# Moving the low-half weight splits of the neighbourhood-attention input projections from VectorE to GpSimd

A Trainium2 kernel in raw Bass, reviewed for correctness before it was run.

## The reference

~~~python
import math
import jax, jax.numpy as jnp
from jax import lax
import numpy as np
D_MODEL = 1024
BATCH = 1
SEQ = 512
DEPTH = 2
GRID_W = 64
CTX_LEN = 256
N_EVEN = (DEPTH + 1) // 2
N_ODD = DEPTH // 2
EPS = 1e-6
NA_HEADS = 8
NA_HEAD_DIM = 64
D_A = NA_HEADS * NA_HEAD_DIM
NA_WIN_H_MAX = 8
NA_WIN_W = 16
D_B = 512
CONV_WIDTH = 31
D_IN_AB = 3 * D_A + 2 * D_B
ML_HEADS = 8
ML_QK_DIM = 64
ML_V_DIM = 128
D_CQK = ML_HEADS * ML_QK_DIM
D_CV = ML_HEADS * ML_V_DIM
ML_SHORT_CONV = 5
ML_CHUNK = 128
D_IN_C = 2 * D_CQK + 2 * D_CV + 4 * ML_HEADS
ROPE_BASE = 10000.0
D_FF = ((math.ceil(8 * D_MODEL / 3) + 255) // 256) * 256
kernel_name = 'hybrid_na_conformer_mlstm_dit_block'
def rms_norm(x, g):
    xf = x.astype(jnp.float32)
    y = xf * lax.rsqrt(jnp.mean(xf * xf, axis=-1, keepdims=True) + EPS)
    return (y * g.astype(jnp.float32)).astype(x.dtype)
def layer_norm(x, g, b):
    xf = x.astype(jnp.float32)
    mu = jnp.mean(xf, axis=-1, keepdims=True)
    var = jnp.mean(jnp.square(xf - mu), axis=-1, keepdims=True)
    y = (xf - mu) * lax.rsqrt(var + EPS)
    return (y * g.astype(jnp.float32) + b.astype(jnp.float32)).astype(x.dtype)
def modulate(x, g, shift, scale):
    return rms_norm(x, g) * (1 + scale) + shift
def depthwise_conv(x, w, b):
    width = w.shape[0]
    pad = width // 2
    y = lax.conv_general_dilated(x, w[:, None, :].astype(x.dtype), window_strides=(1,),
                                 padding=[(pad, width - 1 - pad)],
                                 dimension_numbers=('NWC', 'WIO', 'NWC'),
                                 feature_group_count=x.shape[-1])
    return y + b
def rope_1d(xa, pos):
    nf = xa.shape[-1] // 2
    inv = ROPE_BASE ** (-jnp.arange(nf, dtype=jnp.float32) / nf)
    ang = pos.astype(jnp.float32)[:, None] * inv[None, :]
    cos = jnp.cos(ang)[None, :, None, :]
    sin = jnp.sin(ang)[None, :, None, :]
    x1 = xa[..., :nf].astype(jnp.float32)
    x2 = xa[..., nf:].astype(jnp.float32)
    return jnp.concatenate([x1 * cos - x2 * sin, x1 * sin + x2 * cos], axis=-1).astype(xa.dtype)
def axial_rope(x, row_pos, col_pos):
    half = x.shape[-1] // 2
    return jnp.concatenate([rope_1d(x[..., :half], row_pos), rope_1d(x[..., half:], col_pos)], axis=-1)
def swiglu(h, w_gate, w_up, w_down):
    return (jax.nn.silu(h @ w_gate) * (h @ w_up)) @ w_down
def neighbourhood_attention(q, k, v, k_ctx, v_ctx, rpb):
    B, T, H, dh = q.shape
    rows = T // GRID_W
    win_h = min(NA_WIN_H_MAX, rows)
    n_loc = win_h * NA_WIN_W
    qg = q.reshape(B, rows, GRID_W, H, dh)
    kg = k.reshape(B, rows, GRID_W, H, dh)
    vg = v.reshape(B, rows, GRID_W, H, dh)
    col = jnp.arange(GRID_W)
    c0 = jnp.clip(col - NA_WIN_W // 2, 0, GRID_W - NA_WIN_W)
    col_idx = c0[:, None] + jnp.arange(NA_WIN_W)[None, :]
    col_rel = col_idx - col[:, None] + (NA_WIN_W - 1)
    rpb_cols = rpb[:, :, col_rel]
    def row_block(r):
        r0 = jnp.clip(r - win_h // 2, 0, rows - win_h)
        q_r = lax.dynamic_index_in_dim(qg, r, axis=1, keepdims=False)
        k_rows = lax.dynamic_slice_in_dim(kg, r0, win_h, axis=1)
        v_rows = lax.dynamic_slice_in_dim(vg, r0, win_h, axis=1)
        k_win = k_rows[:, :, col_idx]
        v_win = v_rows[:, :, col_idx]
        s_loc = jnp.einsum('bchd,bacwhd->bhcaw', q_r, k_win).astype(jnp.float32)
        row_rel = r0 + jnp.arange(win_h) - r + (NA_WIN_H_MAX - 1)
        bias = jnp.take(rpb_cols, row_rel, axis=1).transpose(0, 2, 1, 3)
        s_loc = (s_loc + bias[None].astype(jnp.float32)).reshape(B, H, GRID_W, n_loc)
        s_ctx = jnp.einsum('bchd,bnhd->bhcn', q_r, k_ctx).astype(jnp.float32)
        p = jax.nn.softmax(jnp.concatenate([s_loc, s_ctx], axis=-1), axis=-1).astype(v.dtype)
        p_loc = p[..., :n_loc].reshape(B, H, GRID_W, win_h, NA_WIN_W)
        p_ctx = p[..., n_loc:]
        return (jnp.einsum('bhcaw,bacwhd->bchd', p_loc, v_win)
                + jnp.einsum('bhcn,bnhd->bchd', p_ctx, v_ctx))
    o = lax.map(row_block, jnp.arange(rows))
    return o.transpose(1, 0, 2, 3, 4).reshape(B, T, H * dh)
def na_conv_mixer(h_lat, h_ctx, w_in, q_g, k_g, rpb, conv_w, conv_b, ln_g, ln_b, w_out, ctx_out):
    def project(h):
        B, T, _ = h.shape
        q, k, v, u, gt = jnp.split(h @ w_in, [D_A, 2 * D_A, 3 * D_A, 3 * D_A + D_B], axis=-1)
        heads = lambda a: a.reshape(B, T, NA_HEADS, NA_HEAD_DIM)
        q = rms_norm(heads(q), q_g) * NA_HEAD_DIM ** -0.5
        k = rms_norm(heads(k), k_g)
        return q, k, heads(v), u * jax.nn.sigmoid(gt)
    def conv_module(glu):
        y = depthwise_conv(glu, conv_w, conv_b)
        return jax.nn.silu(layer_norm(y, ln_g, ln_b))
    qc, kc, vc, glu_c = project(h_ctx)
    ql, kl, vl, glu_l = project(h_lat)
    att_lat = neighbourhood_attention(ql, kl, vl, kc, vc, rpb)
    out_lat = jnp.concatenate([att_lat, conv_module(glu_l)], axis=-1) @ w_out
    out_ctx = None
    if ctx_out:
        B, N = qc.shape[:2]
        s = jnp.einsum('bnhd,bmhd->bhnm', qc, kc).astype(jnp.float32)
        p = jax.nn.softmax(s, axis=-1).astype(vc.dtype)
        att_c = jnp.einsum('bhnm,bmhd->bnhd', p, vc).reshape(B, N, D_A)
        out_ctx = jnp.concatenate([att_c, conv_module(glu_c)], axis=-1) @ w_out
    return out_lat, out_ctx
def mlstm_chunkwise(q, k, v, ig, lf, state, return_h):
    B, H, T, dk = q.shape
    L = min(ML_CHUNK, T)
    nc = T // L
    def chunks(a):
        a = a.astype(jnp.float32).reshape(a.shape[:2] + (nc, L) + a.shape[3:])
        return jnp.moveaxis(a, 2, 0)
    causal = jnp.tril(jnp.ones((L, L), dtype=bool))
    def step(carry, xs):
        S, n, m = carry
        qc, kc, vc, igc, lfc = xs
        b = jnp.cumsum(lfc, axis=-1)
        b_end = b[..., -1]
        w_end = b_end[..., None] - b + igc
        m_new = jnp.maximum(b_end + m, jnp.max(w_end, axis=-1))
        decay = jnp.exp(b_end + m - m_new)
        wk = jnp.exp(w_end - m_new[..., None])
        S_new = decay[..., None, None] * S + jnp.einsum('bhl,bhlk,bhlv->bhkv', wk, kc, vc)
        n_new = decay[..., None] * n + jnp.einsum('bhl,bhlk->bhk', wk, kc)
        if not return_h:
            return (S_new, n_new, m_new), None
        g = b + m[..., None]
        dmat = jnp.where(causal, b[..., :, None] - b[..., None, :] + igc[..., None, :], -jnp.inf)
        m_q = jnp.maximum(g, jnp.max(dmat, axis=-1))
        p = jnp.exp(dmat - m_q[..., None]) * jnp.einsum('bhik,bhjk->bhij', qc, kc)
        inter = jnp.exp(g - m_q)
        num = inter[..., None] * jnp.einsum('bhik,bhkv->bhiv', qc, S) + jnp.einsum('bhij,bhjv->bhiv', p, vc)
        den = inter * jnp.einsum('bhik,bhk->bhi', qc, n) + jnp.sum(p, axis=-1)
        h = num / jnp.maximum(jnp.abs(den), jnp.exp(-m_q))[..., None]
        return (S_new, n_new, m_new), h
    carry, h = lax.scan(step, state, (chunks(q), chunks(k), chunks(v), chunks(ig), chunks(lf)))
    if return_h:
        h = jnp.moveaxis(h, 0, 2).reshape(B, H, T, -1)
    return h, carry
def mlstm_mixer(h_lat, h_ctx, w_in, conv_w, conv_b, gate_b, norm_g, w_out, row_pos, col_pos, ctx_out):
    def project(h, use_rope):
        B, T, _ = h.shape
        qk, v, o, gates = jnp.split(h @ w_in, [2 * D_CQK, 2 * D_CQK + D_CV, 2 * D_CQK + 2 * D_CV], axis=-1)
        qk = jax.nn.silu(depthwise_conv(qk, conv_w, conv_b))
        q, k = jnp.split(qk, 2, axis=-1)
        q = q.reshape(B, T, ML_HEADS, ML_QK_DIM) * ML_QK_DIM ** -0.5
        k = k.reshape(B, T, ML_HEADS, ML_QK_DIM)
        if use_rope:
            q = axial_rope(q, row_pos, col_pos)
            k = axial_rope(k, row_pos, col_pos)
        v = v.reshape(B, T, ML_HEADS, ML_V_DIM)
        heads = lambda a: jnp.transpose(a, (0, 2, 1, 3))
        g = jnp.transpose(gates.astype(jnp.float32) + gate_b.astype(jnp.float32), (0, 2, 1))
        ig_f, ig_b, fg_f, fg_b = jnp.split(g, 4, axis=1)
        return (heads(q), heads(k), heads(v), o, ig_f, ig_b,
                jax.nn.log_sigmoid(fg_f), jax.nn.log_sigmoid(fg_b))
    rev = lambda a: jnp.flip(a, axis=2)
    qc, kc, vc, oc, igf_c, igb_c, lff_c, lfb_c = project(h_ctx, False)
    ql, kl, vl, ol, igf_l, igb_l, lff_l, lfb_l = project(h_lat, True)
    B, H = ql.shape[:2]
    zero = (jnp.zeros((B, H, ML_QK_DIM, ML_V_DIM), jnp.float32),
            jnp.zeros((B, H, ML_QK_DIM), jnp.float32),
            jnp.zeros((B, H), jnp.float32))
    hcf, st_f = mlstm_chunkwise(qc, kc, vc, igf_c, lff_c, zero, ctx_out)
    hcb, st_b = mlstm_chunkwise(rev(qc), rev(kc), rev(vc), rev(igb_c), rev(lfb_c), zero, ctx_out)
    hlf, _ = mlstm_chunkwise(ql, kl, vl, igf_l, lff_l, st_f, True)
    hlb, _ = mlstm_chunkwise(rev(ql), rev(kl), rev(vl), rev(igb_l), rev(lfb_l), st_b, True)
    def finish(h, o):
        Bh, Hh, T, dv = h.shape
        h = rms_norm(jnp.transpose(h, (0, 2, 1, 3)), norm_g.reshape(Hh, dv)).reshape(Bh, T, Hh * dv)
        return (h.astype(o.dtype) * jax.nn.sigmoid(o)) @ w_out
    out_lat = finish(hlf + rev(hlb), ol)
    out_ctx = finish(hcf + rev(hcb), oc) if ctx_out else None
    return out_lat, out_ctx
def setup_inputs(seed: int = 0) -> dict:
    key = jax.random.key(seed)
    ks = iter(jax.random.split(key, 40))
    nrm = lambda shape, s: jax.random.normal(next(ks), shape, jnp.float32) * s
    D = D_MODEL
    inp = {}
    inp['x'] = nrm((BATCH, SEQ, D), 1.0)
    inp['c'] = nrm((BATCH, D), 1.0)
    inp['ctx'] = nrm((BATCH, CTX_LEN, D), 1.0)
    inp['c_ctx'] = nrm((D,), 1.0)
    inp['ada_w'] = nrm((DEPTH, D, 6 * D), 0.5 * D ** -0.5)
    inp['ada_b'] = nrm((DEPTH, 6 * D), 0.02)
    inp['norm_mix_g'] = 1.0 + nrm((DEPTH, D), 0.02)
    inp['norm_ffn_g'] = 1.0 + nrm((DEPTH, D), 0.02)
    inp['ffn_w_gate'] = nrm((DEPTH, D, D_FF), D ** -0.5)
    inp['ffn_w_up'] = nrm((DEPTH, D, D_FF), D ** -0.5)
    inp['ffn_w_down'] = nrm((DEPTH, D_FF, D), D_FF ** -0.5)
    inp['ab_w_in'] = nrm((N_EVEN, D, D_IN_AB), D ** -0.5)
    inp['na_q_norm_g'] = 1.0 + nrm((N_EVEN, NA_HEAD_DIM), 0.02)
    inp['na_k_norm_g'] = 1.0 + nrm((N_EVEN, NA_HEAD_DIM), 0.02)
    inp['na_rpb'] = nrm((N_EVEN, NA_HEADS, 2 * NA_WIN_H_MAX - 1, 2 * NA_WIN_W - 1), 0.1)
    inp['conv_w'] = nrm((N_EVEN, CONV_WIDTH, D_B), CONV_WIDTH ** -0.5)
    inp['conv_b'] = nrm((N_EVEN, D_B), 0.02)
    inp['conv_ln_g'] = 1.0 + nrm((N_EVEN, D_B), 0.02)
    inp['conv_ln_b'] = nrm((N_EVEN, D_B), 0.02)
    inp['ab_w_out'] = nrm((N_EVEN, D_A + D_B, D), (D_A + D_B) ** -0.5)
    inp['ml_w_in'] = nrm((N_ODD, D, D_IN_C), D ** -0.5)
    inp['ml_conv_w'] = nrm((N_ODD, ML_SHORT_CONV, 2 * D_CQK), ML_SHORT_CONV ** -0.5)
    inp['ml_conv_b'] = nrm((N_ODD, 2 * D_CQK), 0.02)
    inp['ml_gate_b'] = jnp.concatenate([nrm((N_ODD, 2 * ML_HEADS), 0.1),
                                        3.0 + nrm((N_ODD, 2 * ML_HEADS), 0.5)], axis=-1)
    inp['ml_norm_g'] = 1.0 + nrm((N_ODD, D_CV), 0.02)
    inp['ml_w_out'] = nrm((N_ODD, D_CV, D), D_CV ** -0.5)
    return inp
def reference(x, c, ctx, c_ctx, ada_w, ada_b, norm_mix_g, norm_ffn_g, ffn_w_gate, ffn_w_up, ffn_w_down,
              ab_w_in, na_q_norm_g, na_k_norm_g, na_rpb, conv_w, conv_b, conv_ln_g, conv_ln_b, ab_w_out,
              ml_w_in, ml_conv_w, ml_conv_b, ml_gate_b, ml_norm_g, ml_w_out):
    T = x.shape[1]
    t = jnp.arange(T)
    row_pos = t // GRID_W
    col_pos = t % GRID_W
    s_lat = jax.nn.silu(c)
    s_ctx = jax.nn.silu(c_ctx)
    for l in range(DEPTH):
        last = l == DEPTH - 1
        j = l // 2
        mod_lat = (s_lat @ ada_w[l] + ada_b[l])[:, None, :]
        mod_ctx = s_ctx @ ada_w[l] + ada_b[l]
        sh1, sc1, g1, sh2, sc2, g2 = jnp.split(mod_lat, 6, axis=-1)
        csh1, csc1, cg1, csh2, csc2, cg2 = jnp.split(mod_ctx, 6, axis=-1)
        h_lat = modulate(x, norm_mix_g[l], sh1, sc1)
        h_ctx = modulate(ctx, norm_mix_g[l], csh1, csc1)
        if l % 2 == 0:
            out_lat, out_ctx = na_conv_mixer(h_lat, h_ctx, ab_w_in[j], na_q_norm_g[j], na_k_norm_g[j], na_rpb[j],
                                             conv_w[j], conv_b[j], conv_ln_g[j], conv_ln_b[j], ab_w_out[j],
                                             not last)
        else:
            out_lat, out_ctx = mlstm_mixer(h_lat, h_ctx, ml_w_in[j], ml_conv_w[j], ml_conv_b[j], ml_gate_b[j],
                                           ml_norm_g[j], ml_w_out[j], row_pos, col_pos, not last)
        x = x + g1 * out_lat
        x = x + g2 * swiglu(modulate(x, norm_ffn_g[l], sh2, sc2), ffn_w_gate[l], ffn_w_up[l], ffn_w_down[l])
        if not last:
            ctx = ctx + cg1 * out_ctx
            ctx = ctx + cg2 * swiglu(modulate(ctx, norm_ffn_g[l], csh2, csc2),
                                     ffn_w_gate[l], ffn_w_up[l], ffn_w_down[l])
    return x
_drawn_inputs = setup_inputs
def setup_inputs(seed=0):
    import zlib
    import numpy as np
    out = dict(_drawn_inputs(seed))
    spreads = {}
    factors = {'norm_mix_g': 8.0,
     'norm_ffn_g': 6.523,
     'na_q_norm_g': 8.0,
     'na_k_norm_g': 8.0,
     'na_rpb': 8.0,
     'conv_b': 8.0,
     'conv_ln_g': 24.254,
     'conv_ln_b': 25.829,
     'ml_conv_b': 64.0,
     'ml_norm_g': 64.0}
    for name, (base, spread) in spreads.items():
        noise = np.random.default_rng([zlib.crc32(name.encode()), seed]).standard_normal(out[name].shape)
        drawn = base * np.exp(spread * noise) if base else spread * noise
        out[name] = __import__('jax').numpy.asarray(drawn.astype(out[name].dtype))
    for name, factor in factors.items():
        out[name] = (out[name] * factor).astype(out[name].dtype)
    return out
~~~

## The kernel before

This version passed the check below.

Parts that the change does not touch are left out, as marked.

~~~python
import concourse.bass as bass
from concourse import mybir
from contextlib import ExitStack
import numpy as np
D = 1024
KT = D // 128
LAT, CTX = 512, 256
T = LAT + CTX
F = 2816
FT = F // 128
GD_END = 59
GROUPS = ((0, 8), (8, 8), (16, 6))
GRID = 64
ROWS = LAT // GRID
WIN = 16
TAPS = 31
MTAPS = 5
EPS = 1e-6
BIG = 1e30
CH = LAT // 128
NC = T // 128
R_V = 0
R_AB = R_V + 4
R_O0 = R_AB + 16
R_F0 = R_O0 + 8
R_ML = R_F0 + 2 * FT + 24
R_GATE = R_ML + 16
R_O1 = R_GATE + 8
R_F1 = R_O1 + 8
NR = R_F1 + 2 * FT + 24
SM = {}
# ... lines 32 to 37 left out
NSM = _at
CN = {}
# ... lines 40 to 44 left out
NCN = _at
KB_OFF = (0, 64, 192, 320, 448)
VSLOT = {1: 0, 2: 1, 3: 2, 5: 3, 6: 4, 0: 5, 4: 6}
VPIECES = ((1, 64, 128), (2, 192, 128), (3, 320, 128), (5, 512, 128), (6, 640, 128), (0, 0, 64), (4, 448, 64))
# ... lines 49 to 55 left out
def program(nc, A, out):
    f32, f32r = mybir.dt.float32, mybir.dt.float32r
    ACT, ALU, AX = mybir.ActivationFunctionType, mybir.AluOpType, mybir.AxisListType
    ctx = ExitStack()
    with ctx:
        def sb(name, shape, dt=f32):
            return ctx.enter_context(nc.sbuf_tensor(name, shape, dt))
        def sem(name):
            return ctx.enter_context(nc.semaphore(name))
        X = sb("X", [128, KT, T])
        h_hi, h_lo = sb("h_hi", [128, KT, T], f32r), sb("h_lo", [128, KT, T], f32r)
        c_hi, c_lo = sb("c_hi", [128, KT, T], f32r), sb("c_lo", [128, KT, T], f32r)
        raw = sb("raw", [128, 2, 1024])
        w_hi, w_lo = sb("w_hi", [128, 2, KT, 128], f32r), sb("w_lo", [128, 2, KT, 128], f32r)
        adaw = sb("adaw", [128, 2, 1024])
        small = sb("small", [128, NSM])
        const = sb("const", [128, NCN])
        mod = sb("mod", [128, 96, 2])
        amod = sb("amod", [128, 4, KT, 2])
        sT = sb("sT", [128, KT, 32])
        NSCR = 11000
        scr = sb("scr", [128, NSCR])
        PS = ctx.enter_context(nc.psum_tensor("PS", [128, 8, 512], f32))
        PSf = PS[:, :, :].rearrange("p b n -> p (b n)")
        G = [PSf[:, 0:1024], PSf[:, 1024:2048]]
        x_spill = nc.dram_tensor("x_spill", (128, KT, LAT), f32, kind="Internal").ap()
# ... lines 82 to 107 left out
        braw, at = carve(Xf, at, ROWS, 8, 32)
        assert at <= KT * T
        Vt, at = carve(scr, 0, 7, 512)
        bx, at = carve(scr, at, 448 + 512 + 448)
# ... lines 112 to 121 left out
        BX = (0, 448, 960)
# ... lines 123 to 125 left out
        kw, at = carve(Xf, at, 2, NC, 128)
        assert at <= KT * T
        vaug, at = carve(scr, 0, 2, NC, 129)
        qpad, at = carve(scr, at, LAT + 4)
# ... lines 130 to 162 left out
        ssq, at = carve(adf, at, 2, CH)
        gb, at = carve(adf, at, 32)
        assert at <= 2048, at
        nrow = arow
        eps, qg8 = sb("eps", [128, 1]), sb("qg8", [128, 1])
        wg_raw = Eb[:, 0:256]
        wg_hi, wg_lo = (v[:, 0, 0:256].rearrange("p (k n) -> p k n", k=KT) for v in (c_hi, c_lo))
        s_raw = [sem("raw0_loaded"), sem("raw1_loaded")]
        s_hi, s_lo, s_gemm = sem("w_hi_ready"), sem("w_lo_ready"), sem("product_done")
        s_gf = [sem("psum0_free"), sem("psum1_free")]
        s_small, s_x, s_const = sem("small_loaded"), sem("x_loaded"), sem("const_loaded")
        s_ada0 = [sem(f"ada_first{i}_loaded") for i in range(4)]
        s_adl = [sem("ada0_loaded"), sem("ada1_loaded")]
        s_adf = [sem(f"ada_ffn{i}_loaded") for i in range(4)]
        s_sT, s_adm, s_mod, s_amod = sem("cond_ready"), sem("ada_product_done"), sem("mod_ready"), sem("amod_ready")
        s_sz, s_adr, s_ads = sem("cond_zeroed"), sem("ada_rows_copied"), sem("ada_sums_done")
        s_nsq, s_nss, s_nrs = sem("norm_square_ready"), sem("norm_sum_done"), sem("norm_rstd_ready")
        s_nln, s_nt, s_naf = sem("norm_log_ready"), sem("norm_scaled_ready"), sem("norm_affine_ready")
        s_nhi, s_h = sem("norm_hi_ready"), sem("h_ready")
        s_hhi, s_hid = sem("hidden_hi_ready"), sem("hidden_ready")
        s_braw, s_vX, s_v = sem("bias_loaded"), sem("v_transposed"), sem("v_ready")
        s_zero, s_bx, s_pool = sem("zeroed"), sem("bias_masked"), sem("pool_step")
        s_sq, s_ss, s_ln, s_rs = sem("qk_square"), sem("qk_sum"), sem("qk_log"), sem("qk_rstd")
        s_S, s_neg, s_E, s_Pn = sem("scores_ready"), sem("neg_max_ready"), sem("exp_ready"), sem("probs_ready")
        s_mx = sem("max_ready")
        s_Tr, s_PT, s_O, s_ahi, s_alo = (sem("probs_transposed"), sem("probsT_ready"), sem("attn_done"),
                                         sem("attn_hi_ready"), sem("attn_lo_ready"))
        s_conv = sem("conv_step")
        s_lns, s_lnp, s_lna, s_lnd, s_cat = sem("ln_stat_done"), sem("ln_act"), sem("ln_rstd"), sem("ln_step"), sem("cat_ready")
        s_q8, s_eps, s_xpart = sem("gain_scaled"), sem("eps_set"), sem("x_latent_updated")
        s_rel = sem('relu_done')
        s_PTa, s_rr = sem("probsT_full_ready"), sem("rsum_inverse")
        s_spill, s_back = sem("x_spilled"), sem("x_back")
        s_gw, s_wgh, s_wgl, s_g1, s_g2 = sem("gatew_loaded"), sem("gatew_hi"), sem("gatew_lo"), sem("gate_pe"), sem("gate_dve")
        s_g3 = sem("gate_act")
        s_pad, s_mcv, s_sil, s_rot, s_rope = sem("padded"), sem("mconv_step"), sem("silu_ready"), sem("rot_done"), sem("rope_step")
        s_kT, s_kw, s_vt1, s_vtp, s_va = sem("k_transposed"), sem("kw_ready"), sem("vt_ready"), sem("vt_transposed"), sem("vaug_ready")
        s_su, s_st = sem("update_done"), sem("state_step")
        s_kq, s_rs2, s_R, s_E2, s_ib, s_qi = (sem("kq_done"), sem("rsel_ready"), sem("R_done"), sem("E_ready"),
                                              sem("inter_ready"), sem("qi_ready"))
        s_km, s_Pm, s_num, s_den, s_hs, s_ha = (sem("kqm_ready"), sem("pm_ready"), sem("num_done"), sem("den_step"),
                                                sem("head_out"), sem("head_sum"))
        s_rn, s_rna, s_hn = sem("rms_act"), sem("rms_dve"), sem("head_normed")
        s_hT, s_og, s_otmp, s_ohi, s_ocat = (sem("headT_done"), sem("o_sigmoid"), sem("o_tmp"), sem("o_hi"), sem("ocat_ready"))
        s_out = sem("out_stored")
        block = ctx.enter_context(nc.Block())
        NORM_T = (T, T, T, LAT)
        def norm_cols(w):
            return ((0, 0, LAT), (1, LAT, T)) if NORM_T[w] == T else ((0, 0, LAT),)
        @block.sync
        def _(sp):
            sp.dma_start(small[:], A["small"]).then_inc(s_small, 16)
            scr_w = scr[:, 0:8192].rearrange("p (a n) -> p a n", a=8)
            for i in range(2):
                sp.dma_start(scr_w[:, 4 * i:4 * i + 4], A["ada"][4 * i:4 * i + 4].rearrange("a p n -> p a n"))\
                  .then_inc(s_ada0[i], 16)
            sp.dma_start(X[:], A["xT"]).then_inc(s_x, 16)
            sp.dma_start(const[:], A["const"]).then_inc(s_const, 16)
            for i in range(2, 4):
                sp.wait_ge(s_adm, 4 * (i - 1))
                sp.dma_start(scr_w[:, 4 * i - 8:4 * i - 4], A["ada"][4 * i:4 * i + 4].rearrange("a p n -> p a n"))\
                  .then_inc(s_ada0[i], 16)
            for r in range(2):
                sp.dma_start(raw[:, r], A["w"][r]).then_inc(s_raw[r], 16)
            with sp.Fori(1, NR // 2) as i:
                r = sp.snap(2 * i)
                for j in range(2):
                    src = A["w"][bass.ds(sp.snap(r + j), 1)].rearrange("a p n -> p (a n)")
                    sp.wait_ge(s_lo, r + (j - 1))
                    sp.dma_start(raw[:, j], src).then_inc(s_raw[j], 16)
        @block.gpsimd
        def _(pool):
            pool.wait_ge(s_h, 8)
            for v in (glu[:], bx[:]):
                nc.gpsimd.memset(v, 0.0).then_inc(s_zero, 1)
            for c in range(16):
                src = bass.AP(A["rpb"].tensor, 7 * 384 + 7 * 48 + 15 - c, [[384, 8], [-48, 64], [1, 32]])
                pool.dma_start(braw[8 * c:8 * c + 8].rearrange("p a h k -> p (a h) k"), src).then_inc(s_braw, 16)
            pool.wait_ge(s_braw, 256)
            pool.wait_ge(s_zero, 2)
            for H in range(8):
                if H:
                    pool.wait_ge(s_mx, 4 * H)
                for kind, first, k0, k1, kb0, kn, keep in (
                        (0, 256, 8, 16, 8, 8, "low"), (0, 320, 16, 24, 16, 16, None), (0, 320, 24, 32, 16, 16, "high"),
                        (1, 256, 0, 16, 0, 16, "low"), (1, 384, 16, 32, 16, 16, "high"),
                        (2, 256, 0, 8, 0, 16, "low"), (2, 256, 8, 16, 0, 16, None), (2, 384, 16, 24, 16, 8, "high")):
                    dst = bx[:, BX[kind] + first:BX[kind] + first + 8 * kn].rearrange("p (a k) -> p a k", a=8)
                    dst = dst[:, :, k0 - kb0:k1 - kb0]
                    src = braw[:, :, H, k0:k1]
                    if keep is None:
                        i = nc.gpsimd.tensor_copy(dst, src)
                    elif keep == "low":
                        i = nc.gpsimd.affine_select(out=dst, in_=src, compare_op=ALU.is_ge, fill=-BIG, base=8 * k0 + 7,
                                                    pattern=[[0, 8], [8, k1 - k0]], channel_multiplier=-1)
                    else:
                        i = nc.gpsimd.affine_select(out=dst, in_=src, compare_op=ALU.is_ge, fill=-BIG, base=120 - 8 * k0,
                                                    pattern=[[0, 8], [-8, k1 - k0]], channel_multiplier=1)
                    i.then_inc(s_bx, 1)
            pool.wait_ge(s_g2, GD_END)
            for n in range(16):
                H, d = n // 2, n % 2
                if n:
                    pool.wait_ge(s_R, n)
                row = nrow[0:48, d, None, :].to_broadcast([48, CH, 128])
                pick = ident[0:48, H:32:8][:, :, None].to_broadcast([48, CH, 128])
                nc.gpsimd.tensor_tensor(rsel[0:48].rearrange("p (c i) -> p c i", c=CH), row, pick, ALU.mult)\
                    .then_inc(s_rs2, 1)
        def split_hi(act, half, j, first=False):
            act.wait_ge(s_raw[j], 16 * half + 16)
            if not first:
                act.wait_ge(s_gemm, 2 * half + (j - 1))
            nc.scalar.activation(w_hi[:, j], raw[:, j].rearrange("p (k n) -> p k n", k=KT), ACT.Copy).then_inc(s_hi, 1)
        def split_lo(dve, half, j):
            dve.wait_ge(s_hi, 2 * half + (j + 1))
            nc.vector.tensor_tensor(w_lo[:, j], raw[:, j].rearrange("p (k n) -> p k n", k=KT),
                                    w_hi[:, j].bitcast(f32), ALU.subtract).then_inc(s_lo, 1)
        def product(pe, half, j, m_hi, m_lo, cols, k_tiles=KT, first=False, part=None):
            k0, k1 = part or (0, k_tiles)
            if k0 == 0:
                pe.wait_ge(s_lo, 2 * half + (j + 1))
                if not first:
                    pe.wait_ge(s_gf[j], half)
            n = 3 * k0
            for k in range(k0, k1):
                for w, m in ((w_hi, m_hi), (w_hi, m_lo), (w_lo, m_hi)):
                    n += 1
                    for a, b in cols:
                        last = nc.tensor.matmul(G[j][:, a:b], w[:, j, k], m[:, k, a:b],
                                                start=(n == 1), stop=(n == 3 * k_tiles))
            if k1 == k_tiles:
                last.then_inc(s_gemm, 1)
        BOTH = ((0, LAT), (LAT, T))
        ONLY = ((0, LAT),)
        SSA = PSf[:, 2048:2048 + T]
        SSB = PSf[:, 3072:3072 + T]
        ADP, ADM = PSf[:, 5 * 512:5 * 512 + 32], PSf[:, 0:16]
        PB, OB = (6, 2), (7, 3)
        ADQ = PSf[:, 5 * 512:5 * 512 + 8]
        ADA_UNIT = (0, 1, 2, 3, 5, 6, 7, 8)
        LAY_COLS = (BOTH, ONLY)
        SH1, SC1, G1, SH2, SC2, G2 = (8 * i for i in range(6))
        NORM_SH = (SH1, SH2, 48 + SH1, 48 + SH2)
        NORM_SC = (SC1, SC2, 48 + SC1, 48 + SC2)
        MOD_N = (1, 5, 17, 17)
        XUP = {1: R_O0 + 8, 2: R_ML, 3: R_O1 + 8}
        def attn_hi(act, hp, u):
            h, t, U = u // 6, u % 6, 12 * hp + u
            act.wait_ge(s_O, U + 1)
            dst, src = attn_views(c_hi, hp, h, t, U)
            nc.scalar.activation(dst, src, ACT.Copy).then_inc(s_ahi, 1)
        def attn_views(c, hp, h, t, U):
            hr = slice(64 * h, 64 * h + 64)
            src = PS[hr, OB[U % 2], 0:128]
            if t < 4:
                dst = c[hr, hp, 0:LAT].rearrange("p (r t c) -> p t c r", r=ROWS, t=4)[:, t]
                return dst, src.rearrange("p (c r) -> p c r", c=16)
            return c[hr, hp, LAT + 128 * (t - 4):LAT + 128 * (t - 3)], src
        def transpose_v(pe, i):
            if i:
                pe.wait_ge(s_v, 2 * i)
            pe.wait_ge(s_gf[i % 2], i // 2 + 1)
# ... lines 325 to 329 left out
        def _(act):
# ... lines 331 to 334 left out
            def norm(w):
# ... lines 336 to 338 left out
                else:
                    for j in range(2):
                        act.wait_ge(s_gf[j], XUP[w] // 2)
                for k in range(KT):
                    n = 8 * w + k
                    if k >= 2:
# ... lines 345 to 351 left out
                na = 16 * w
                for k in range(KT):
                    n = 8 * w + k
                    act.wait_ge(s_nt, n + 1)
# ... lines 356 to 364 left out
            def ffn(layer):
                cols = NORM_T[2 * layer]  if layer == 0 else LAT
                R = R_F0 if layer == 0 else R_F1
# ... lines 368 to 398 left out
            def out_proj(layer):
                R = R_O0 if layer == 0 else R_O1
# ... lines 401 to 430 left out
            for hp in range(4):
                r = R_AB + 4 * hp
                half = r // 2
                split_hi(act, half, 1)
# ... lines 435 to 548 left out
            for hp in range(4):
# ... lines 550 to 564 left out
                for u in range(4):
                    n, h, d, H = 4 * hp + u, u // 2, u % 2, 2 * hp + u // 2
                    E = Eb[:]
# ... lines 568 to 606 left out
        def _(dve):
            V = nc.vector
            def norm(w):
# ... lines 610 to 615 left out
                scaled(0)
                for k in range(KT):
                    n = 8 * w + k
                    if k + 1 < KT:
                        if k >= 1:
                            dve.wait_ge(s_nhi, n)
                        scaled(k + 1)
                    dve.wait_ge(s_nhi, n + 1)
                    V.tensor_tensor(h_lo[:, k, 0:cols], nt2[:, k % 2, 0:cols], h_hi[:, k, 0:cols].bitcast(f32),
                                    ALU.subtract).then_inc(s_h, 1)
            def mod_add(a, n, src):
                b = small[:, SM["ada_b"][0]:SM["ada_b"][1]]
# ... lines 628 to 641 left out
            def ffn(layer):
                cols = T if layer == 0 else LAT
                segs = norm_cols(2 * layer + 1) if layer == 0 else ((0, 0, LAT),)
                R = R_F0 if layer == 0 else R_F1
                for g, (f0, nf) in enumerate(GROUPS):
                    with dve.Fori(0, nf) as i:
                        half = dve.snap(i + R // 2)
                        n = dve.snap(i + layer * FT + f0)
                        split_lo(dve, half, 1)
                        split_lo(dve, half + 1, 0)
                        dve.wait_ge(s_gf[0], half + 1)
                        dve.wait_ge(s_gemm, 2 * half + 2)
                        V.tensor_tensor(ftmp[:, 0:cols], G[1][:, 0:cols], sg[:, 0:cols], ALU.mult).then_inc(s_gf[1], 1)
                        dve.wait_ge(s_hhi, n + 1)
                        V.tensor_tensor(c_lo[:, bass.ds(i, 1), 0:cols].rearrange("p a n -> p (a n)"), ftmp[:, 0:cols],
                                        c_hi[:, bass.ds(i, 1), 0:cols].bitcast(f32).rearrange("p a n -> p (a n)"),
                                        ALU.subtract).then_inc(s_hid, 1)
                    R += 2 * nf
                    last = 1 if (layer == 1 and g == 2) else 0
                    with dve.Fori(0, 4 - last) as i:
                        half = dve.snap(i + R // 2)
                        o = dve.snap(2 * i)
                        split_lo(dve, half, 1)
                        residual(half, 0, o, 48 * layer + G2, segs)
                        split_lo(dve, half + 1, 0)
                        residual(half, 1, o + 1, 48 * layer + G2, segs)
                        if layer == 0:
                            a = dve.snap(4 * i + (48 + 16 * g))
                            rnd = dve.snap(i + (12 + 4 * g))
                            dve.wait_ge(s_ads, rnd + 1)
                            b = small[:, SM["ada_b"][0]:SM["ada_b"][1]]
                            V.tensor_tensor(mod[:, bass.ds(a, 4)], ADQ.rearrange("p (a s) -> p a s", s=2),
                                            b[:, bass.ds(a, 4)][:, :, None].to_broadcast([128, 4, 2]), ALU.add)\
                                .then_inc(s_mod, 1)
                    if last:
                        half = (NR - 2) // 2
                        split_lo(dve, half, 1)
                        residual(half, 0, 6, 48 * layer + G2, segs)
                        residual(half, 1, 7, 48 * layer + G2, segs)
                    R += 8
            def out_proj(layer, segs):
                R = R_O0 if layer == 0 else R_O1
                with dve.Fori(0, 4) as i:
                    half = dve.snap(i + R // 2)
                    o = dve.snap(2 * i)
                    split_lo(dve, half, 1)
                    residual(half, 0, o, 48 * layer + G1, segs)
                    split_lo(dve, half + 1, 0)
                    residual(half, 1, o + 1, 48 * layer + G1, segs)
            V.memset(sT[:], 0.0).then_inc(s_sz, 1)
            V.memset(eps[:], EPS).then_inc(s_eps, 1)
            dve.wait_ge(s_small, 16)
            V.tensor_scalar(qg8[:], sm("q_g", 0), 0.125, None, ALU.mult).then_inc(s_q8, 1)
            dve.wait_ge(s_ads, 4)
            mod_add(0, 16, ADP.rearrange("p (a s) -> p a s", s=2))
            dve.wait_ge(s_mod, 1)
            gain(0, sm("mix_g", 0, 8))
            norm(0)
            split_lo(dve, 0, 0)
            for i in range(4):
                split_lo(dve, (i + 1) // 2, (i + 1) % 2)
                dve.wait_ge(s_vX, i + 1)
                V.tensor_copy(Vt[:, 0:5, 128 * i:128 * i + 128],
                              PSf[:, 2048:2048 + 640].rearrange("p (b f) -> p b f", b=5)).then_inc(s_v, 1)
                V.tensor_copy(Vt[0:64, 5:7, 128 * i:128 * i + 128],
                              PSf[0:64, 2048 + 640:2048 + 896].rearrange("p (b f) -> p b f", b=2)).then_inc(s_v, 1)
            dve.wait_ge(s_q8, 1)
            dve.wait_ge(s_zero, 2)
            cs = [0]
            def conv_steps(hp, n):
                for _ in range(n):
                    j = cs[0] - TAPS * hp
                    if j >= TAPS:
                        return
                    y, src, w = convy[:, hp], glu[:, j:j + 798], sm("conv_w", TAPS * hp + j)
                    if j:
                        dve.wait_ge(s_conv, cs[0])
                        V.scalar_tensor_tensor(out=y, in0=src, scalar=w, in1=y, op0=ALU.mult, op1=ALU.add)\
                            .then_inc(s_conv, 1)
                    else:
                        dve.wait_ge(s_gf[0], R_AB // 2 + 2 * hp + 2)
                        V.tensor_scalar(y, src, w, sm("conv_b", hp), ALU.mult, ALU.add).then_inc(s_conv, 1)
                    cs[0] += 1
            def attn_lo(hp, u):
                h, t, U = u // 6, u % 6, 12 * hp + u
                dve.wait_ge(s_ahi, U + 1)
                dst, src = attn_views(c_lo, hp, h, t, U)
                hi, _ = attn_views(c_hi, hp, h, t, U)
                V.tensor_tensor(dst, src, hi.bitcast(f32), ALU.subtract).then_inc(s_alo, 1)
            for hp in range(4):
                r = R_AB + 4 * hp
                half = r // 2
                split_lo(dve, half, 1)
                split_lo(dve, half + 1, 0)
                for x in range(2):
                    dve.wait_ge(s_rs, 2 * hp + x + 1)
                    g, rs, gn = G[x], rsb[:, x], (qg8[:], sm("k_g", 0))[x]
                    gr = g[:, 0:LAT].rearrange("p (a c) -> p a c", a=ROWS)
                    rr = rs[:, 0:LAT].rearrange("p (a c) -> p a c", a=ROWS)
                    def scale(dst, a, b):
                        return V.scalar_tensor_tensor(out=dst, in0=a, scalar=gn, in1=b, op0=ALU.mult, op1=ALU.mult)
                    if x == 0:
                        scale(qB[:, 0:LAT].rearrange("p (c a) -> p a c", a=ROWS), gr, rr)
                        scale(qB[:, LAT:T], g[:, LAT:T], rs[:, LAT:T]).then_inc(s_gf[x], 1)
                    else:
                        for b, n in enumerate((8, 16, 16, 16, 8)):
                            c0 = (0, 8, 24, 40, 56)[b]
                            scale(kB[:, KB_OFF[b]:KB_OFF[b] + 8 * n].rearrange("p (a c) -> p a c", a=ROWS),
                                  gr[:, :, c0:c0 + n], rr[:, :, c0:c0 + n])
                        scale(kB[:, LAT:T], g[:, LAT:T], rs[:, LAT:T]).then_inc(s_gf[x], 1)
                split_lo(dve, half + 1, 1)
                dve.wait_ge(s_gf[1], half + 2)
                if hp:
                    dve.wait_ge(s_conv, TAPS * hp)
                V.tensor_tensor(glu[:, 15:15 + LAT], G[0][:, 0:LAT], sgm[:, 0:LAT], ALU.mult)
                V.tensor_tensor(glu[:, 557:557 + CTX], G[0][:, LAT:T], sgm[:, LAT:T], ALU.mult).then_inc(s_gf[0], 1)
                split_lo(dve, half + 2, 0)
                def biased_max(u):
                    h, t, U = u // 6, u % 6, 12 * hp + u
                    H = 2 * hp + h
                    nk = 256 + sum(b[2] for b in key_blocks(t)[2:])
                    m, ng = atmp[:, U % 2:U % 2 + 1], atmp[:, 2 + U % 2:3 + U % 2]
                    dve.wait_ge(s_S, U + 1)
                    if t < 4:
                        dve.wait_ge(s_bx, 8 * (H + 1))
                        if U >= 2:
                            dve.wait_ge(s_Tr, U - 1)
                        kind = (0, 1, 1, 2)[t]
                        V.tensor_tensor_reduce(out=Pb[:, U % 2, 0:nk], in0=PS[:, 4 + U % 2, 0:nk],
                                               in1=bx[:, BX[kind]:BX[kind] + nk], scale=1.0, scalar=-3e38,
                                               op0=ALU.add, op1=ALU.max, accum_out=m).then_inc(s_mx, 1)
                        dve.wait_ge(s_mx, 4 * H + t + 1)
                        V.tensor_scalar(ng, m, -1.0, None, ALU.mult).then_inc(s_neg, 1)
                    else:
                        V.tensor_reduce(out=ng, in_=PS[:, 4 + U % 2, 0:nk], axis=AX.X, op=ALU.max, negate=True)\
                            .then_inc(s_neg, 1)
                biased_max(0)
                for u in range(12):
                    t, U = u % 6, 12 * hp + u
                    if u < 11:
                        biased_max(u + 1)
                    nk = 256 + sum(b[2] for b in key_blocks(t)[2:])
                    rinv = atmp[:, 6 + U % 2:7 + U % 2]
                    dve.wait_ge(s_E, U + 1)
                    V.reciprocal(rinv, atmp[:, 4 + U % 2:5 + U % 2]).then_inc(s_rr, 1)
                    dve.wait_ge(s_rr, U + 1)
                    V.tensor_scalar(Pb[:, U % 2, 0:nk], Pb[:, U % 2, 0:nk], rinv, None, ALU.mult).then_inc(s_Pn, 1)
                    conv_steps(hp, 3 if u < 7 else 2)
                    if u >= 2:
                        attn_lo(hp, u - 2)
                attn_lo(hp, 10)
                attn_lo(hp, 11)
                dve.wait_ge(s_ads, 6 + 2 * hp)
                mod_add(16 + 8 * hp, 8, ADM.rearrange("p (a s) -> p a s", s=2))
            assert cs[0] == 4 * TAPS
            dve.wait_ge(s_mod, 5)
            gain(1, sm("ffn_g", 0, 8))
            dve.wait_ge(s_lns, 1)
            for i in range(4):
                for y, m in ((convy[:, i, 0:LAT], SSA[:, 0:LAT]), (convy[:, i, 542:798], SSA[:, LAT:T])):
                    V.scalar_tensor_tensor(out=y, in0=m, scalar=-1.0 / 512, in1=y, op0=ALU.mult, op1=ALU.add)\
                        .then_inc(s_lnd, 1)
            dve.wait_ge(s_lnd, 8)
            dve.wait_ge(s_lna, 2)
            for i in range(4):
                if i >= 2:
                    dve.wait_ge(s_lna, 2 * i)
                for (a, b), y in (((0, LAT), convy[:, i, 0:LAT]), ((LAT, T), convy[:, i, 542:798])):
                    V.tensor_tensor(lnt[:, i % 2, a:b], y, lnm[:, 0, a:b], ALU.mult).then_inc(s_lnd, 1)
                dve.wait_ge(s_lna, 2 * i + 4)
                V.tensor_tensor(c_lo[:, 4 + i], lnm[:, 1], c_hi[:, 4 + i].bitcast(f32), ALU.subtract).then_inc(s_cat, 1)
            dve.wait_ge(s_x, 32)
            out_proj(0, norm_cols(0))
            norm(1)
            ffn(0)
            dve.wait_ge(s_mod, 17)
            gain(2, sm("mix_g", 8, 8))
            gain(3, sm("ffn_g", 8, 8))
            norm(2)
            dve.wait_ge(s_wgh, 1)
            V.tensor_tensor(wg_lo.rearrange("p k n -> p (k n)"), wg_raw,
                            wg_hi.rearrange("p k n -> p (k n)").bitcast(f32), ALU.subtract).then_inc(s_wgl, 1)
            g2 = [0]
            def step(i):
                g2[0] += 1
                i.then_inc(s_g2, 1)
                dve.wait_ge(s_g2, g2[0])
            def dch(v):
                return v.rearrange("p (d c h) -> p d c h", d=2, c=NC)
            dve.wait_ge(s_g1, 1)
            step(V.tensor_tensor(gall[:], PS[:, 4, 0:192].rearrange("p (c n) -> p c n", c=NC),
                                 gb[:, None, :].to_broadcast([128, NC, 32]), ALU.add))
            fg = gall[:, :, 16:32]
            b0 = bb[:, 0].rearrange("p (c n) -> p c n", c=NC)
            step(V.scalar_tensor_tensor(out=b0, in0=fg, scalar=-1.0, in1=fg, op0=ALU.mult, op1=ALU.min))
            dve.wait_ge(s_g3, 2)
            for d in range(2):
                i = V.scalar_tensor_tensor(out=lf[:, d], in0=fg[:, :, 8 * d:8 * d + 8], scalar=0.0,
                                           in1=b0[:, :, 8 * d:8 * d + 8], op0=ALU.min, op1=ALU.subtract)
            step(i)
            dve.wait_ge(s_g1, 2)
            step(V.tensor_copy(bb[:].rearrange("p a n -> p (a n)"), PS[:, 5, 0:192]))
            step(V.tensor_tensor(dch(ga[:]), gall[:, :, 0:16].rearrange("p c (d h) -> p d c h", d=2), dch(bb[:, 0]),
                                 ALU.subtract))
            dve.wait_ge(s_g1, 3)
            step(V.tensor_copy(arow[0:48].rearrange("p a n -> p (a n)"), PS[0:48, 6, 0:256]))
# ... lines 848 to 855 left out
            ORDER = ((4, 5, 0, 1, 2, 3), (5, 4, 3, 2, 1, 0))
# ... lines 857 to 870 left out
            step(V.tensor_tensor(ge[:, 0], bb[:, 1], mB, ALU.add))
            step(V.tensor_tensor(ge[:, 0], ge[:, 0], mA, ALU.subtract))
            step(V.tensor_tensor(ge[:, 1], bb[:, 1], ga, ALU.add))
            step(V.tensor_tensor(ge[:, 1], ge[:, 1], mA, ALU.subtract))
            step(V.tensor_tensor(ge[:, 2], bb[:, 0], rcol, ALU.add))
            step(V.tensor_scalar(nga, ga, -1.0, None, ALU.mult))
# ... lines 877 to 894 left out
            def finish(n):
                hp, h, d = n // 4, n % 4 // 2, n % 2
                H = 2 * hp + h
# ... lines 898 to 923 left out
            def rms_apply(hp):
# ... lines 925 to 928 left out
                dve.wait_ge(s_hn, 2 * hp + 2)
            split_lo(dve, R_ML // 2, 1)
            for hp in range(4):
                r = R_ML + 4 * hp
                half = r // 2
                for x, (pad, y, n) in enumerate(((qpad, qs, LAT), (kpad, ks, LAT + 4 + CTX))):
# ... lines 935 to 943 left out
                    if hp == 0:
                        split_lo(dve, half + 1, x)
                if hp:
                    rms_squares(hp - 1)
# ... lines 948 to 970 left out
                for d in range(2):
                    if d:
                        dve.wait_ge(s_su, 2 * hp + 2)
                    for s in range(NC - 1):
# ... lines 975 to 981 left out
                        chain(i, s_st, st)
                split_lo(dve, half + 2, 0)
                if hp < 3:
                    split_lo(dve, half + 2, 1)
                if hp:
                    rms_apply(hp - 1)
                for u in range(4):
# ... lines 989 to 1005 left out
                    if u == 2 and hp < 3:
                        split_lo(dve, half + 3, 0)
                finish(4 * hp + 3)
                if hp < 3:
                    split_lo(dve, half + 3, 1)
            rms_squares(3)
            rms_apply(3)
            for o in range(8):
                r = R_GATE + o
                split_lo(dve, (r + 1) // 2, (r + 1) % 2)
                dve.wait_ge(s_hT, o + 1)
                dve.wait_ge(s_gf[o % 2], r // 2 + 1)
# ... lines 1018 to 1022 left out
                dve.wait_ge(s_ohi, o + 1)
                V.tensor_tensor(c_lo[:, o, 0:LAT], qi[:, o % 2], c_hi[:, o, 0:LAT].bitcast(f32), ALU.subtract)\
                    .then_inc(s_ocat, 1)
            dve.wait_ge(s_back, 16)
# ... lines 1027 to 1030 left out
        def _(pe):
            MM = nc.tensor.matmul
            def norm(w):
                for k in range(KT):
                    n = 8 * w + k
                    pe.wait_ge(s_nsq, n + 1)
                    for _, a, b in norm_cols(w):
                        last = MM(SSA[:, a:b], ones, nt[:, k % 2, a:b], start=(k == 0), stop=(k == KT - 1))
                    last.then_inc(s_nss, 1)
            def ada_row(w, bank, q):
                for k in range(KT):
                    g = 32 * (k % 4)
                    last = MM(PS[g:g + 32, bank, 128 * q:128 * q + 128], sT[:, k], w[:, 128 * k:128 * k + 128],
# ... lines 1044 to 1049 left out
            def ffn(layer):
                cols = LAY_COLS[layer]
                R = R_F0 if layer == 0 else R_F1
# ... lines 1053 to 1074 left out
            def out_proj(layer):
                R = R_O0 if layer == 0 else R_O1
# ... lines 1077 to 1101 left out
            for hp in range(4):
                r = R_AB + 4 * hp
                half = r // 2
                if hp:
# ... lines 1106 to 1200 left out
            for c in range(NC):
                for k in range(KT):
                    for n, (x, w) in enumerate(((h_hi, wg_hi), (h_lo, wg_hi), (h_hi, wg_lo))):
                        last = MM(PS[:, 4, 32 * c:32 * c + 32], x[:, k, 128 * c:128 * c + 128], w[:, k],
                                  start=(k == 0 and n == 0), stop=(k == KT - 1 and n == 2))
            last.then_inc(s_g1, 1)
            pe.wait_ge(s_g2, 3)
# ... lines 1208 to 1226 left out
            ORDER = ((4, 5, 0, 1, 2, 3), (5, 4, 3, 2, 1, 0))
            STEP = ((2, 3, 4, 5), (5, 4, 3, 2))
# ... lines 1229 to 1320 left out
def _chunks(w, tiles):
    K, N = w.shape
    v = w.reshape(K // 128, 128, N // 128, 128).transpose(2, 1, 0, 3).reshape(N // 128, 128, K)
    return v[np.asarray(tiles)]
def _ffn_chunks(wg, wu, wd):
    out = []
    g, u = _chunks(wg, range(FT)), _chunks(wu, range(FT))
    for f0, nf in GROUPS:
        out.append(np.stack([g[f0:f0 + nf], u[f0:f0 + nf]], 1).reshape(2 * nf, 128, 1024))
        d = _chunks(wd[128 * f0:128 * (f0 + nf)], range(KT))
        out.append(np.pad(d, ((0, 0), (0, 0), (0, 1024 - 128 * nf))))
    return out
def _columns(v):
    return np.ascontiguousarray(v.reshape(-1, 128).T)
def _layout(i):
# ... lines 1336 to 1348 left out
    small = np.concatenate([
# ... lines 1350 to 1354 left out
        _columns(f["ml_conv_b"]), _columns(f["ml_norm_g"]),
        np.stack([f["c"][0].reshape(KT, 128), f["c_ctx"].reshape(KT, 128)], 2).transpose(1, 0, 2).reshape(128, 16),
    ], 1)
    assert small.shape == (128, NSM)
    rpb = np.pad(f["na_rpb"][0][::-1, ::-1].transpose(1, 0, 2), ((0, 0), (0, 0), (8, 9)))
    xT = np.concatenate([f["x"][0], f["ctx"][0]]).T.reshape(KT, 128, T).transpose(1, 0, 2)
    return {
        "w": w, "small": small, "rpb": rpb, "xT": xT, "const": _constants(),
        "ada": np.concatenate([_chunks(f["ada_w"][l], range(48)) for l in range(2)]),
        "gate_w": ml[:, 3072:].reshape(KT, 128, 32).transpose(1, 0, 2).reshape(128, 256),
        "gate_b": f["ml_gate_b"][0],
    }
# ... lines 1367 to 1383 left out
def kernel(**inputs):
# ... lines 1385 to 1388 left out
    for name, v in _layout(inputs).items():
        a = np.ascontiguousarray(v)
        arrays[f"in_{name}"] = a
        A[name] = nc.dram_tensor(f"in_{name}", a.shape, mybir.dt.from_np(a.dtype), kind="ExternalInput").ap()
    out = nc.dram_tensor("out_x", (128, KT, LAT), mybir.dt.float32, kind="ExternalOutput").ap()
# ... lines 1394 to 1398 left out
~~~

## The change

During the four head-pair passes of the first mixer, VectorE carries the query/key scaling, the convolution taps and the softmax work. Four weight-residual subtractions per pass also sit in its queue. The change issues those subtractions on GpSimd, just before it masks the bias of each odd head, with the same wait on `s_hi` and the same increment of `s_lo`. The rows before and after the four passes stay on VectorE, so PE and the weight loader keep their wait values.

~~~diff
--- before.py
+++ after.py
@@ -239,9 +239,19 @@
                 src = bass.AP(A["rpb"].tensor, 7 * 384 + 7 * 48 + 15 - c, [[384, 8], [-48, 64], [1, 32]])
                 pool.dma_start(braw[8 * c:8 * c + 8].rearrange("p a h k -> p (a h) k"), src).then_inc(s_braw, 16)
             pool.wait_ge(s_braw, 256)
             pool.wait_ge(s_zero, 2)
+            def split_lo(half, j):
+                pool.wait_ge(s_hi, 2 * half + (j + 1))
+                nc.gpsimd.tensor_tensor(w_lo[:, j], raw[:, j].rearrange("p (k n) -> p k n", k=KT),
+                                        w_hi[:, j].bitcast(f32), ALU.subtract).then_inc(s_lo, 1)
             for H in range(8):
+                if H % 2:
+                    half = R_AB // 2 + H - 1
+                    split_lo(half, 1)
+                    split_lo(half + 1, 0)
+                    split_lo(half + 1, 1)
+                    split_lo(half + 2, 0)
                 if H:
                     pool.wait_ge(s_mx, 4 * H)
                 for kind, first, k0, k1, kb0, kn, keep in (
                         (0, 256, 8, 16, 8, 8, "low"), (0, 320, 16, 24, 16, 16, None), (0, 320, 24, 32, 16, 16, "high"),
@@ -730,10 +740,8 @@
                 V.tensor_tensor(dst, src, hi.bitcast(f32), ALU.subtract).then_inc(s_alo, 1)
             for hp in range(4):
                 r = R_AB + 4 * hp
                 half = r // 2
-                split_lo(dve, half, 1)
-                split_lo(dve, half + 1, 0)
                 for x in range(2):
                     dve.wait_ge(s_rs, 2 * hp + x + 1)
                     g, rs, gn = G[x], rsb[:, x], (qg8[:], sm("k_g", 0))[x]
                     gr = g[:, 0:LAT].rearrange("p (a c) -> p a c", a=ROWS)
@@ -748,15 +756,13 @@
                             c0 = (0, 8, 24, 40, 56)[b]
                             scale(kB[:, KB_OFF[b]:KB_OFF[b] + 8 * n].rearrange("p (a c) -> p a c", a=ROWS),
                                   gr[:, :, c0:c0 + n], rr[:, :, c0:c0 + n])
                         scale(kB[:, LAT:T], g[:, LAT:T], rs[:, LAT:T]).then_inc(s_gf[x], 1)
-                split_lo(dve, half + 1, 1)
                 dve.wait_ge(s_gf[1], half + 2)
                 if hp:
                     dve.wait_ge(s_conv, TAPS * hp)
                 V.tensor_tensor(glu[:, 15:15 + LAT], G[0][:, 0:LAT], sgm[:, 0:LAT], ALU.mult)
                 V.tensor_tensor(glu[:, 557:557 + CTX], G[0][:, LAT:T], sgm[:, LAT:T], ALU.mult).then_inc(s_gf[0], 1)
-                split_lo(dve, half + 2, 0)
                 def biased_max(u):
                     h, t, U = u // 6, u % 6, 12 * hp + u
                     H = 2 * hp + h
                     nk = 256 + sum(b[2] for b in key_blocks(t)[2:])
~~~

## The check

The check is the build for the chip, then a run in the instruction-level simulator with its race detector on. The run must end, and the outputs must be finite and agree with the reference within bounds. The ways it can end:

A. it passes
B. a data race: two accesses to the same memory (SBUF, PSUM or DRAM) that nothing orders, a PSUM bank conflict among them
C. a semaphore race: a wait that different increments can meet, or an increment or clear that is not ordered with a wait and can change what the wait sees
D. deadlock or hang: instructions wait on each other for ever, whether the build finds the cycle, the simulator stops, or the run times out
E. NaN or inf turns up in an output or on the way
F. wrong values: finite, but they differ from the reference by more than the check allows
G. a read of memory that was never written or still holds another tile's data, or an access out of bounds
H. the build refuses the kernel: no space, an operand or instruction that the hardware rules do not allow, or a check of the builder such as low-precision accumulation
I. the chip stops the program with an error

## The review, before the run

**Row arithmetic.** `R_AB` is 4. The V phase on VectorE splits rows 0 to 4, ending with `split_lo(dve, 2, 0)`. For H = 1, 3, 5, 7 the new `half = R_AB // 2 + H - 1` gives 2, 4, 6, 8. GpSimd therefore covers rows 5–8, 9–12, 13–16 and 17–20, and `out_proj(0)` resumes on VectorE at row 21. No row is missing or doubled, so the total on `s_lo` is unchanged.

**Deadlock.** H = 0 masks wait only for `s_h`, `s_braw` and `s_zero`. The splits for pass hp follow the masks of H = 2·hp, which wait for `s_mx` of the previous pass only. They precede the `s_mx` wait of H = 2·hp+1. The old VectorE code also needed `split_hi(half+2, 0)` before its first `biased_max`, so ScalarE can supply it. No cycle was found.

**Buffers in steady state.** `w_lo[:, j]` is protected because `split_hi` waits on `s_gemm` for the previous product in that slot, and the new split waits on `s_hi`. `raw[:, j]` is protected by the loader's `sp.wait_ge(s_lo, r + (j - 1))`. Both depend on `s_lo` rising in row order.

**Handover back, row 20 to 21.** VectorE waits `s_bx` ≥ 64 for head 7. Those masks follow `split_lo(10, 0)` in the GpSimd queue, so VectorE's later increment is ordered. Safe.

**Handover out, row 4 to 5.** This is the place that deserves the least trust.
- VectorE's row 4 raises `s_lo` to 5. It runs in iteration i = 3 of the V loop, after the i = 2 `Vt` copies, which wait `s_vX` ≥ 3.
- GpSimd's row 5 waits only `s_hi` ≥ 6, after `s_h`, `s_braw` and `s_zero`.
- ScalarE's `split_hi(act, 2, 1)` waits `s_gemm` ≥ 2·2 + 0 = 4, meaning the product of row 3. That product waited `s_lo` ≥ 4, so it proves rows 0–3 are split and says nothing of row 4.

No shown wait places VectorE's row 4 before GpSimd's row 5. Previously one queue ordered them. The skill's architecture overview says engines are independent and ordered only by semaphores.

If GpSimd increments first, `s_lo` reads 5 while `w_lo[:, 0]` still holds row 2. PE's `pe.wait_ge(s_lo, 2 * half + (j + 1))` for row 4 is exactly ≥ 5, and so is the loader's wait for row 6 into `raw[:, 0]`. Each can be met by VectorE's increment or by GpSimd's. PE could then use a stale or half-written `w_lo[:, 0]`, and the load could overwrite data VectorE is still reading.

Timing does not clearly rescue it. `s_gemm` = 4 releases one side while VectorE may still have two PSUM copies and a 1024-element subtract ahead. Even if VectorE wins in the run, a detector that asks for order should object. Only a ScalarE wait on VectorE's progress in the omitted V-phase code could close this.

**PSUM order lost with the move.** VectorE's `split_lo(half, 1)` followed `attn_lo(hp, 11)`, which reads bank 3 inside `G[1]`, and at hp = 0 it followed the last `Vt` copies from banks 4 and 5. For hp > 0, `mod_add` reads bank 0 after `attn_lo`. The row `(half, 0)` split came before that read, so PE must already wait for it explicitly, probably under its `if hp:`. At hp = 0 the first `SSA` write needs `s_v` to reach 8, and that line is not visible. This is a secondary suspicion of a data race.

**Operands and numerics.** GpSimd touches only SBUF here. The argument order matches the existing `rsel` call, and output dtype and formula match the VectorE form. The local `split_lo` shadows nothing that function needs. The subtraction is the same one.

Chances: A 13%, B 14%, C 63%, D 3%, E 1%, F 3%, G 1%, H 2%, I 0%.

Forecast: C.

## The result

The version failed with a semaphore race.

~~~text
SemaphoreRace: SP (I-10384) waits for semaphore $103 w_lo_ready >= 5, which can be met by DVE (I-2360) (incremented it to 5) and also by Pool (I-132) (incremented it to 6): on hardware the wait may pass after either.
~~~

## The repair

A later version passed the same check. Against the failing version:

~~~diff
--- before.py
+++ after.py
@@ -241,18 +241,20 @@
             pool.wait_ge(s_braw, 256)
             pool.wait_ge(s_zero, 2)
             def split_lo(half, j):
                 pool.wait_ge(s_hi, 2 * half + (j + 1))
                 nc.gpsimd.tensor_tensor(w_lo[:, j], raw[:, j].rearrange("p (k n) -> p k n", k=KT),
                                         w_hi[:, j].bitcast(f32), ALU.subtract).then_inc(s_lo, 1)
             for H in range(8):
                 if H % 2:
                     half = R_AB // 2 + H - 1
+                    if H == 1:
+                        pool.wait_ge(s_lo, R_AB + 1)
                     split_lo(half, 1)
                     split_lo(half + 1, 0)
                     split_lo(half + 1, 1)
                     split_lo(half + 2, 0)
                 if H:
                     pool.wait_ge(s_mx, 4 * H)
                 for kind, first, k0, k1, kb0, kn, keep in (
                         (0, 256, 8, 16, 8, 8, "low"), (0, 320, 16, 24, 16, 16, None), (0, 320, 24, 32, 16, 16, "high"),
                         (1, 256, 0, 16, 0, 16, "low"), (1, 384, 16, 32, 16, 16, "high"),
@@ -811,18 +813,19 @@
             dve.wait_ge(s_lna, 2)
             for i in range(4):
                 if i >= 2:
                     dve.wait_ge(s_lna, 2 * i)
                 for (a, b), y in (((0, LAT), convy[:, i, 0:LAT]), ((LAT, T), convy[:, i, 542:798])):
                     V.tensor_tensor(lnt[:, i % 2, a:b], y, lnm[:, 0, a:b], ALU.mult).then_inc(s_lnd, 1)
                 dve.wait_ge(s_lna, 2 * i + 4)
                 V.tensor_tensor(c_lo[:, 4 + i], lnm[:, 1], c_hi[:, 4 + i].bitcast(f32), ALU.subtract).then_inc(s_cat, 1)
             dve.wait_ge(s_x, 32)
+            dve.wait_ge(s_lo, R_O0 + 1)
             out_proj(0, norm_cols(0))
             norm(1)
             ffn(0)
             dve.wait_ge(s_mod, 17)
             gain(2, sm("mix_g", 8, 8))
             gain(3, sm("ffn_g", 8, 8))
             norm(2)
             dve.wait_ge(s_wgh, 1)
             V.tensor_tensor(wg_lo.rearrange("p k n -> p (k n)"), wg_raw,
~~~

## Which parts matter

Each of these was run through the same check:

- only the part of the repair at lines 250 to 250 (from `split_lo(half, 1)`) of the failing version: passed the check
- only the part of the repair at lines 820 to 820 (from `out_proj(0, norm_cols(0))`) of the failing version: failed with a semaphore race, as before

## Why

**The fault.** The change splits the increments of one counting semaphore between two engines and leaves the first handover unordered. `s_lo` is `w_lo_ready`. A wait for row r means "≥ r + 1", so such waits are all sound only if the increments arrive in row order. Before the change every increment came from VectorE's single queue.

**The two increments.** In the V phase VectorE does `split_lo(dve, 0, 0)` and then `split_lo(dve, (i + 1) // 2, (i + 1) % 2)` for i = 0 to 3, which are rows 0 to 4. Row 4 should bring the count to 5. GpSimd's first split is at H = 1. There `half = R_AB // 2 + H - 1` is 2 and `split_lo(half, 1)` is row 5, which should bring the count to 6.

**What GpSimd waits for.** It waits for `s_hi` ≥ 6, after its earlier `s_h`, `s_braw` and `s_zero` waits. Behind `s_hi` = 6 stands ScalarE's split of row 5, which itself waits for two things:
- `s_gemm` ≥ 4, so the product of row 3 is done, and that product waited for `s_lo` ≥ 4.
- The load of row 5, which waited for `s_lo` ≥ 4 by `sp.wait_ge(s_lo, r + (j - 1))` with r = 4, j = 1.

Both chains prove that rows 0 to 3 were split. Neither mentions row 4, which VectorE issues only after the `Vt` copies of trip i = 2. So rows 4 and 5 can be split in either order.

**The message.** The loader's wait has the value 5 only for r = 6, j = 0, the load of row 6 into `raw[:, 0]`. It is meant to hold until VectorE has read row 4 from that buffer. In the run, increments 1 to 4 can only be rows 0 to 3. DVE then made 5 (row 4) and Pool made 6 (row 5). Had Pool come first, its increment would have made 5 and the load could have started too early. The tool refuses the wait because either increment can meet it.

PE's wait for row 4 has the same value, 5. The message names only SP. Whether PE's wait is equally exposed is not settled.

**The repair.** `pool.wait_ge(s_lo, R_AB + 1)`, taken only at H = 1, holds GpSimd until the count is 5. Pool has added nothing at that point, so only VectorE's row 4 can bring it there. From then on Pool's row 5 is always the sixth increment, and every later Pool row follows in Pool's own queue. This supplies the missing order, so it is a cure and does not merely silence the check. Run alone, this part passed.

**The other line.** `dve.wait_ge(s_lo, R_O0 + 1)` waits for 21 before `out_proj(0, norm_cols(0))`. It guards the handover back, from Pool's row 20 to VectorE's row 21. Alone it failed with a semaphore race, as before, and the check passes without it. That handover already had an order: VectorE's `dve.wait_ge(s_bx, 8 * (H + 1))` reaches 64 for H = 7, and those masks come after `split_lo(half + 2, 0)`, row 20, in Pool's queue. The line has no part in the fault.

The PSUM order that left VectorE's queue with the splits was no fault for this check. The repair's wait covers row 4, which VectorE issues before the last `Vt` copies, so it does not restore that order, and the repaired version still passed.

## On a chip

It could do harm: if GpSimd's row 5 finishes first, the loader may overwrite `raw[:, 0]` with row 6 before VectorE has read row 4, and `w_lo[:, 0]` could then hold row 6 minus the high half of row 4, in whole or in part. This rests on the code and on the Trainium skill's architecture overview, which says the engines run independently and are ordered only by semaphores. In the simulated run VectorE came first, and no chip run is shown.

## The review in hindsight

The review was right in both cause and letter. The deciding step was to ask what stands behind `s_hi` ≥ 6: it worked `split_hi(act, 2, 1)` out to `s_gemm` ≥ 4 and concluded that this "proves rows 0–3 are split and says nothing of row 4". It then named the wait that the tool later printed, the loader's wait for row 6 into `raw[:, 0]`, and said it "can be met by VectorE's increment or by GpSimd's".

It also judged the handover back safe through `s_bx` ≥ 64, and the run with only the first part of the repair agrees.

Two small points remain. The `s_gemm` chain was only one of those behind `s_hi` ≥ 6. Another, the load of row 5 through `s_raw`, was not worked out; it ends at `s_lo` ≥ 4 and changes nothing. The secondary suspicion about PSUM order did not hold, as the repaired version passed without restoring that order.

## What to carry to other kernels

When work that increments a counting semaphore moves to another engine, the order one queue used to give is lost at each handover. Take the last increment of the old engine and the first of the new one, and follow every wait of the latter back to a number: if together they prove fewer than n increments, n being the old engine's final count, a wait for n may be met by either engine. Here one wait by the new engine on that same semaphore, for the old engine's final count and before the new engine had added anything, supplied the order that was missing at the handover out; any other order that the old queue gave has to be checked separately. Check both the handover out and the handover back, since one may already be ordered by another semaphore.
